# A change to a kernel

A Trainium2 kernel in Tile for eight cores. Each change is traced through the code before it is run; then its result is given, and at the end why.

## The reference

~~~python
import jax, jax.numpy as jnp
from jax import lax
import numpy as np
D_MODEL = 1024
BATCH = 1
SEQ = 512
DEPTH = 1
MIX_WIDTH = D_MODEL
CONV_WIDTH = D_MODEL // 2
CONV_GROUPS = 8
CONV_GROUP_DIM = CONV_WIDTH // CONV_GROUPS
CONV_KSIZE = 31
GMLP_WIDTH = MIX_WIDTH - CONV_WIDTH
GMLP_HEADS = 8
GMLP_HEAD_DIM = GMLP_WIDTH // GMLP_HEADS
CHUNK = 128
N_GROUPS = 4
EXPERTS_PER_GROUP = 8
N_EXPERTS = N_GROUPS * EXPERTS_PER_GROUP
TOP_K_INNER = 2
D_EXPERT = D_MODEL // 4
N_MOD = 6
EPS = 1e-6
kernel_name = "hybrid_conv_gmlp_hmoe_block"
def rms_norm(x, g):
    xf = x.astype(jnp.float32)
    y = xf * lax.rsqrt(jnp.mean(xf * xf, axis=-1, keepdims=True) + EPS)
    return (y * g.astype(jnp.float32)).astype(x.dtype)
def layer_norm(x, g, b):
    xf = x.astype(jnp.float32)
    mu = jnp.mean(xf, axis=-1, keepdims=True)
    var = jnp.mean(jnp.square(xf - mu), axis=-1, keepdims=True)
    y = (xf - mu) * lax.rsqrt(var + EPS)
    return (y * g.astype(jnp.float32) + b.astype(jnp.float32)).astype(x.dtype)
def modulate(h, shift, scale):
    return h * (1 + scale[:, None, :]) + shift[:, None, :]
def conv_module(z, w_dw, b_dw, ln_g, ln_b):
    a, g = jnp.split(z, 2, axis=-1)
    y = a * jax.nn.sigmoid(g)
    y = lax.conv_general_dilated(
        y, w_dw[:, None, :].astype(y.dtype), window_strides=(1,),
        padding=((CONV_KSIZE - 1, 0),),
        dimension_numbers=("NWC", "WIO", "NWC"),
        feature_group_count=CONV_WIDTH) + b_dw
    B, S, _ = y.shape
    y = layer_norm(y.reshape(B, S, CONV_GROUPS, CONV_GROUP_DIM), ln_g, ln_b)
    return jax.nn.silu(y.reshape(B, S, CONV_WIDTH))
def chunked_sgu(z, ln_g, ln_b, w_s, b_s):
    u, v = jnp.split(jax.nn.gelu(z), 2, axis=-1)
    B, S, _ = u.shape
    v = v.reshape(B, S // CHUNK, CHUNK, GMLP_HEADS, GMLP_HEAD_DIM)
    v = layer_norm(v, ln_g, ln_b)
    w = w_s * jnp.tril(jnp.ones((CHUNK, CHUNK), dtype=w_s.dtype))
    mixed = jnp.einsum("hts,bcshd->bcthd", w, v) + b_s.T[None, None, :, :, None]
    return u * mixed.reshape(B, S, GMLP_WIDTH)
def hier_moe(h, w_coarse, b_coarse, w_fine, b_fine, w_gate, w_up, w_down):
    B, S, D = h.shape
    t = h.reshape(B * S, D)
    coarse_p = jax.nn.softmax((t @ w_coarse + b_coarse).astype(jnp.float32), axis=-1)
    grp = jnp.argmax(coarse_p, axis=-1)
    p_grp = jnp.max(coarse_p, axis=-1)
    fine_logits = (jnp.einsum("td,gde->tge", t, w_fine) + b_fine).astype(jnp.float32)
    fine_sel = jnp.take_along_axis(fine_logits, grp[:, None, None], axis=1)[:, 0]
    fine_p = jax.nn.softmax(fine_sel, axis=-1)
    top_v, top_i = lax.top_k(fine_p, TOP_K_INNER)
    top_v = top_v / jnp.sum(top_v, axis=-1, keepdims=True)
    inner = jnp.sum(jax.nn.one_hot(top_i, EXPERTS_PER_GROUP, dtype=jnp.float32) * top_v[..., None], axis=1)
    gates = (jax.nn.one_hot(grp, N_GROUPS, dtype=jnp.float32)[:, :, None]
             * (p_grp[:, None, None] * inner[:, None, :])).reshape(B * S, N_EXPERTS).astype(h.dtype)
    y = jnp.zeros_like(t)
    for e in range(N_EXPERTS):
        hid = jax.nn.silu(t @ w_gate[e]) * (t @ w_up[e])
        y = y + gates[:, e:e + 1] * (hid @ w_down[e])
    return y.reshape(B, S, D)
def setup_float32(seed: int = 0) -> dict:
    key = jax.random.key(0)
    ks = jax.random.split(key, 24)
    f32 = jnp.float32
    L, D = DEPTH, D_MODEL
    n = lambda k, shape, s: jax.random.normal(k, shape, f32) * s
    return {
        "x": n(ks[0], (BATCH, SEQ, D), 1.0),
        "c": n(ks[1], (BATCH, D), 1.0),
        "w_ada": n(ks[2], (L, D, N_MOD * D), 0.5 * D ** -0.5),
        "b_ada": n(ks[3], (L, N_MOD * D), 0.01),
        "g_mix": 1.0 + n(ks[4], (L, D), 0.02),
        "w_in": n(ks[5], (L, D, 2 * MIX_WIDTH), D ** -0.5),
        "conv_w": n(ks[6], (L, CONV_KSIZE, CONV_WIDTH), CONV_KSIZE ** -0.5),
        "conv_b": n(ks[7], (L, CONV_WIDTH), 0.01),
        "conv_ln_g": 1.0 + n(ks[8], (L, CONV_GROUPS, CONV_GROUP_DIM), 0.02),
        "conv_ln_b": n(ks[9], (L, CONV_GROUPS, CONV_GROUP_DIM), 0.01),
        "sgu_ln_g": 1.0 + n(ks[10], (L, GMLP_HEADS, GMLP_HEAD_DIM), 0.02),
        "sgu_ln_b": n(ks[11], (L, GMLP_HEADS, GMLP_HEAD_DIM), 0.01),
        "sgu_w": n(ks[12], (L, GMLP_HEADS, CHUNK, CHUNK), CHUNK ** -0.5),
        "sgu_b": 1.0 + n(ks[13], (L, GMLP_HEADS, CHUNK), 0.1),
        "w_out": n(ks[14], (L, MIX_WIDTH, D), MIX_WIDTH ** -0.5),
        "g_ffn": 1.0 + n(ks[15], (L, D), 0.02),
        "w_coarse": n(ks[16], (L, D, N_GROUPS), D ** -0.5),
        "b_coarse": n(ks[17], (L, N_GROUPS), 0.01),
        "w_fine": n(ks[18], (L, N_GROUPS, D, EXPERTS_PER_GROUP), D ** -0.5),
        "b_fine": n(ks[19], (L, N_GROUPS, EXPERTS_PER_GROUP), 0.01),
        "w_gate": n(ks[20], (L, N_EXPERTS, D, D_EXPERT), D ** -0.5),
        "w_up": n(ks[21], (L, N_EXPERTS, D, D_EXPERT), D ** -0.5),
        "w_down": n(ks[22], (L, N_EXPERTS, D_EXPERT, D), D_EXPERT ** -0.5),
        "g_final": 1.0 + n(ks[23], (D,), 0.02),
    }
def reference_float32(x, c, w_ada, b_ada, g_mix, w_in, conv_w, conv_b, conv_ln_g, conv_ln_b,
              sgu_ln_g, sgu_ln_b, sgu_w, sgu_b, w_out, g_ffn, w_coarse, b_coarse,
              w_fine, b_fine, w_gate, w_up, w_down, g_final):
    c_act = jax.nn.silu(c)
    for l in range(DEPTH):
        mod = c_act @ w_ada[l] + b_ada[l]
        sh1, sc1, gt1, sh2, sc2, gt2 = jnp.split(mod, N_MOD, axis=-1)
        h = modulate(rms_norm(x, g_mix[l]), sh1, sc1)
        z = h @ w_in[l]
        z_conv = z[..., :2 * CONV_WIDTH]
        z_sgu = z[..., 2 * CONV_WIDTH:]
        y_conv = conv_module(z_conv, conv_w[l], conv_b[l], conv_ln_g[l], conv_ln_b[l])
        y_sgu = chunked_sgu(z_sgu, sgu_ln_g[l], sgu_ln_b[l], sgu_w[l], sgu_b[l])
        mix = jnp.concatenate([y_conv, y_sgu], axis=-1) @ w_out[l]
        x = x + gt1[:, None, :] * mix
        h = modulate(rms_norm(x, g_ffn[l]), sh2, sc2)
        x = x + gt2[:, None, :] * hier_moe(h, w_coarse[l], b_coarse[l], w_fine[l], b_fine[l],
                                           w_gate[l], w_up[l], w_down[l])
    return rms_norm(x, g_final)
_drawn_inputs = setup_float32
def setup_float32(seed=0):
    import zlib
    import numpy as np
    out = dict(_drawn_inputs(seed))
    spreads = {}
    factors = {'b_ada': 4.465,
     'g_mix': 7.957,
     'conv_b': 8.0,
     'conv_ln_g': 8.0,
     'conv_ln_b': 64.0,
     'sgu_ln_g': 8.0,
     'sgu_ln_b': 8.0,
     'sgu_b': 3.194,
     'g_ffn': 5.961,
     'b_coarse': 8.0,
     'b_fine': 8.0,
     'g_final': 8.541}
    for name, (base, spread) in spreads.items():
        noise = np.random.default_rng([zlib.crc32(name.encode()), seed]).standard_normal(out[name].shape)
        drawn = base * np.exp(spread * noise) if base else spread * noise
        out[name] = __import__('jax').numpy.asarray(drawn.astype(out[name].dtype))
    for name, factor in factors.items():
        out[name] = (out[name] * factor).astype(out[name].dtype)
    return out
def setup_inputs():
    return {k: jnp.asarray(v).astype(jnp.bfloat16) for k, v in setup_float32(0).items()}
def reference(**inputs):
    out = reference_float32(**{k: v.astype(jnp.float32) for k, v in inputs.items()})
    return jax.tree.map(lambda v: v.astype(jnp.bfloat16), out)
~~~

## The kernel

This version passes the check below. Parts that the changes do not touch are left out, as marked.

~~~python
from concourse import mybir
import concourse.bass as bass
from concourse.replica_groups import get_cc_xor_peer_info
F32 = mybir.dt.float32
BF = mybir.dt.bfloat16
F16 = mybir.dt.float16
ALU = mybir.AluOpType
ACT = mybir.ActivationFunctionType
AX = mybir.AxisListType
GROUPS = [list(range(8))]
ALL8 = ("core_a", "core_b", "hbm")
EPS = 1e-6
W = 96
WIN = (0, 32, 128, 160)
CAP = 64
FULL = 128
WIDE = 1.3359375
def input_shard_spec():
    return {
        "c": (None, ALL8),
        "w_ada": (None, ALL8, None),
        "conv_w": (None, None, ALL8),
# ... lines 23 to 30 left out
def kernel(tc, ins, outs):
    nc = tc.nc
    with tc.sbuf_pool(name="sb", bufs=1) as P, tc.psum_pool(name="ps", bufs=8) as PP:
        with tc.manual_schedule(engines={mybir.EngineType.PE, mybir.EngineType.Activation, mybir.EngineType.DVE, mybir.EngineType.SP}):
            body(tc, nc, P, PP, ins, outs)
def body(tc, nc, P, PP, ins, outs):
    V, A, T, G, SP = nc.vector, nc.scalar, nc.tensor, nc.gpsimd, nc.sync
    def ps(shape, dt=F32):
        return PP.tile(shape, dt, name="ps", tag="p")
    def exchange(dst, src, stream, **pattern):
        with tc.collective(replica_groups=GROUPS, shared_outs=[dst], sems=1, stream=stream) as cc:
            (r,) = cc.sems
            inc = cc.remote_dma_broadcast_einops(dst, src, remote_sem=r, **pattern)
            cc.wait_inc(r, inc, acquire=[dst])
    def after(later, first):
        tc.add_manual_dep(later.ins, first.ins.name, mybir.DependencyInfo(mybir.DependencyClass.Sync, mybir.DependencyReason.DATA), reason="order")
    c_sb = P.tile([128, 1], BF, name="c_sb")
    SP.dma_start(out=c_sb[:], in_=ins["c"][0].unsqueeze(1))
    ada = P.tile([128, 6144], BF, name="ada", tag="t4")
    SP.dma_start(out=ada[:, 0:2048], in_=ins["w_ada"][0, :, 0:2048])
    stA = P.tile([128, 128], BF, name="stA")
    A.dma_start(out=stA[0:48, :], in_=ins["b_ada"][0].rearrange("(a b) -> a b", b=128))
    A.dma_start(out=stA[48:56, :], in_=ins["g_mix"][0].rearrange("(a b) -> a b", b=128))
    x_sb = P.tile([128, 4, 1024], BF, name="x_sb", tag="t1")
# ... lines 55 to 57 left out
    identf = P.tile([128, 128], F32, name="identf")
    V.memset(identf[:], 1.0)
    G.affine_select(out=identf[:], in_=identf[:], pattern=[[1, 128]], compare_op=ALU.is_equal, fill=0.0, base=0, channel_multiplier=-1)
    stB = P.tile([128, 128], BF, name="stB")
    V.memset(stB[:], 0.0)
    stW = P.tile([32, 64], BF, name="stW")
    G.dma_start(out=stW[0:31], in_=ins["conv_w"][0])
    sw = P.tile([128, 128], BF, name="sw")
    G.dma_start(out=sw[:], in_=ins["sgu_w"][0, 0])
    betab = P.tile([128, 64], BF, name="betab")
    G.dma_start(out=betab[:], in_=ins["sgu_ln_b"][0, 0].partition_broadcast(128))
    sb_row = P.tile([1, 128], BF, name="sb_row")
    G.dma_start(out=sb_row[:], in_=ins["sgu_b"][0])
    cb_row = P.tile([1, 64], BF, name="cb_row")
# ... lines 72 to 75 left out
    stC = P.tile([8, 128], BF, name="stC")
    brow = P.tile([1, 36], BF, name="brow")
    gfr = P.tile([64, 1024], BF, name="gfr")
    sg = P.tile([128, 1], F32, name="sg")
# ... lines 80 to 83 left out
    ones = P.tile([128, 128], BF, name="ones")
    V.memset(ones[:], 1.0)
    wz = P.tile([128, 512], BF, name="wz")
    V.memset(wz[:], 0.0)
    def warm(n):
        p = ps([128, 512])
        for i in range(n):
            T.matmul(p[:], lhsT=wz[:, 0:128], rhs=wz[:], start=True, stop=True)
    warm(8)
    mhalf = P.tile([128, 4], F32, name="mhalf")
    V.memset(mhalf[:], -0.5)
    ident = P.tile([128, 128], BF, name="ident")
    V.tensor_copy(out=ident[:], in_=identf[:])
    ca = P.tile([128, 1], F32, name="ca")
    V.tensor_tensor(out=ca[:], in0=sg[:], in1=c_sb[:], op=ALU.mult)
    chl = P.tile([128, 2], BF, name="chl")
    V.tensor_copy(out=chl[:, 0:1], in_=ca[:])
    V.tensor_tensor(out=chl[:, 1:2], in0=ca[:], in1=chl[:, 0:1], op=ALU.subtract)
    stp = ps([128, 56], BF)
    T.transpose(stp[:], stA[0:56, :], ident[0:56, 0:56])
    cols1 = P.tile([128, 56], F32, name="cols1")
    V.tensor_copy(out=cols1[:], in_=stp[:])
    ident16 = P.tile([128, 128], F16, name="ident16")
    V.tensor_copy(out=ident16[:], in_=identf[:])
    ident2 = P.tile([128, 64], F32, name="ident2")
    V.tensor_tensor(out=ident2[:], in0=identf[:, 0:64], in1=identf[:, 64:128], op=ALU.add)
    def partial_mm(lo, n, name):
        p = ps([128, n, 2])
        for m in range(n):
            T.matmul(p[:, m, :], lhsT=ada[:, (lo + m) * 128:(lo + m + 1) * 128], rhs=chl[:], start=True, stop=True)
        return p
    def partial_send(p, n, name, stream):
        mine = P.tile([128, n], F32, name=name + "_mine")
        red = V.tensor_reduce(out=mine[:], in_=p[:], axis=AX.X, op=ALU.add)
        every = P.tile([128, 8, n], F32, name=name + "_every")
        exchange(every[:], mine[:], stream, repeat="R p m -> S p R m")
        return every, red
    def partial_sum(every, lo, n, name):
        mod = P.tile([128, n], F32, name=name)
        V.tensor_reduce(out=mod[:], in_=every[:].rearrange("p r m -> p m r"), axis=AX.X, op=ALU.add)
        V.tensor_tensor(out=mod[:], in0=mod[:], in1=cols1[:, lo:lo + n], op=ALU.add)
        return mod
# ... lines 126 to 129 left out
    wi = P.tile([128, 8, 4, 64], BF, name="wi", tag="u0")
# ... lines 131 to 136 left out
    wrb = P.tile([128, 8, 36], BF, name="wrb")
    wo = P.tile([128, 8, 1024], BF, name="wo", tag="wo")
    wg = P.tile([128, 4, 8, 256], BF, name="wg")
    wu = P.tile([128, 4, 8, 256], BF, name="wu")
    wd = P.tile([128, 4, 2, 1024], BF, name="wd")
# ... lines 142 to 147 left out
        wo_d.append(SP.dma_start(out=wo[64 * h:64 * h + 64], in_=ins["w_out"][0, 512 * h:512 * h + 512].rearrange("(r p) n -> p r n", p=64)))
    for e in range(4):
        ex_d.append(SP.dma_start(out=wg[:, e], in_=ins["w_gate"][0, bass.ds(pid + 8 * e, 1)].rearrange("e (k p) f -> p (e k) f", p=128)))
        ex_d.append(SP.dma_start(out=wu[:, e], in_=ins["w_up"][0, bass.ds(pid + 8 * e, 1)].rearrange("e (k p) f -> p (e k) f", p=128)))
        ex_d.append(SP.dma_start(out=wd[:, e], in_=ins["w_down"][0, bass.ds(pid + 8 * e, 1)].rearrange("e (k p) f -> p (e k) f", p=128)))
    xT = P.tile([128, 8, 512], BF, name="xT", tag="t2")
    ssx = P.tile([128, 4], F32, name="ssx")
    junk = P.tile([128, 2, 1024], BF, name="junk", tag="u1")
    def xsq(a, eng):
        if eng is A:
            A.activation(junk[:, 0, :], x_sb[:, a, :], ACT.Square, scale=1.0 / 32, accum_out=ssx[:, a:a + 1])
        else:
            eng.scalar_tensor_tensor(out=junk[:, 1, :], in0=x_sb[:, a, :], scalar=1.0 / 1024, in1=x_sb[:, a, :], op0=ALU.mult, op1=ALU.mult, accum_out=ssx[:, a:a + 1])
    vx = P.tile([128, 4], F32, name="vx")
    rsx = P.tile([128, 4], F32, name="rsx")
    rsb = P.tile([128, 512], F32, name="rsb")
    def xT_half(h):
        for kk in range(2):
            p = ps([128, 4, 256], BF)
            for j in range(4):
                for a in range(2):
                    T.transpose(p[:, j, a * 128:(a + 1) * 128], x_sb[:, 2 * h + a, (4 * kk + j) * 128:(4 * kk + j + 1) * 128], ident[:])
            if kk:
                A.copy(xT[:, 4 * kk:4 * kk + 4, h * 256:(h + 1) * 256], p[:])
            else:
                V.tensor_copy(out=xT[:, 4 * kk:4 * kk + 4, h * 256:(h + 1) * 256], in_=p[:])
    def x_rs(h):
        c = slice(2 * h, 2 * h + 2)
        V.tensor_scalar(vx[:, c], ssx[:, c], EPS, None, op0=ALU.add)
        return G.tensor_tensor(out=rsx[:, c], in0=vx[:, c], in1=mhalf[:, 0:2], op=ALU.pow)
    def x_rsb(h):
        prb = ps([128, 256])
        for a in range(2):
            T.matmul(prb[:, a * 128:(a + 1) * 128], lhsT=rsx[:, 2 * h + a:2 * h + a + 1].to_broadcast([128, 128]), rhs=identf[:], start=True, stop=True)
        A.copy(rsb[:, 256 * h:256 * h + 256], prb[:])
# ... lines 183 to 192 left out
    s1 = P.tile([128, 8], F32, name="s1")
    V.scalar_tensor_tensor(out=s1[:], in0=mod1[:, 8:16], scalar=1.0, in1=cols1[:, 48:56], op0=ALU.add, op1=ALU.mult)
    sh1 = P.tile([128, 8, 2], BF, name="sh1")
    V.tensor_copy(out=sh1[:, :, 0], in_=mod1[:, 0:8])
    V.tensor_tensor(out=sh1[:, :, 1], in0=mod1[:, 0:8], in1=sh1[:, :, 0], op=ALU.subtract)
    whl = P.tile([128, 8, 2, 256], BF, name="whl", tag="t3")
    wiF = wi[:].rearrange("p k s c -> p k (s c)")
    cz = P.tile([128, 2], F32, name="cz")
    def w_hi(eng, t, k):
        cs = slice(t * 128, (t + 1) * 128)
        if eng is A:
            A.activation(whl[:, k, 0, cs], wiF[:, k, cs], ACT.Copy, scale=s1[:, k:k + 1])
        else:
            V.tensor_scalar(whl[:, k, 0, cs], wiF[:, k, cs], s1[:, k:k + 1], None, op0=ALU.mult)
    def w_lo(eng, t, k):
        cs = slice(t * 128, (t + 1) * 128)
        eng.scalar_tensor_tensor(out=whl[:, k, 1, cs], in0=wiF[:, k, cs], scalar=s1[:, k:k + 1], in1=whl[:, k, 0, cs], op0=ALU.mult, op1=ALU.subtract)
    def w_lo_pool(t):
        cs = slice(t * 128, (t + 1) * 128)
        tmp = P.tile([128, 3, 128], F32, name=f"wtmp{t}")
        G.tensor_tensor(out=tmp[:], in0=wiF[:, 5:8, cs], in1=s1[:, 5:8].unsqueeze(2).to_broadcast([128, 3, 128]), op=ALU.mult)
        G.tensor_tensor(out=whl[:, 5:8, 1, cs], in0=tmp[:], in1=whl[:, 5:8, 0, cs], op=ALU.subtract)
# ... lines 215 to 223 left out
    def zc(t):
        pc = ps([128, 2])
        for k in range(8):
            T.matmul(pc[:], lhsT=wiF[:, k, t * 128:(t + 1) * 128], rhs=sh1[:, k, :], start=(k == 0), stop=(k == 7))
        return pc
    def zmm(t, h, mid=None):
        p = ps([128, 256])
        for k in range(8):
            if k == 2 and mid:
                mid()
            for hl in range(2):
                T.matmul(p[:], lhsT=whl[:, k, hl, t * 128:(t + 1) * 128], rhs=xT[:, k, 256 * h:256 * h + 256], start=(k == 0 and hl == 0), stop=(k == 7 and hl == 1))
        return p
    yc = P.tile([128, 544], F16, name="yc")
    V.memset(yc[:, 0:30], 0.0)
    sgm = P.tile([64, 512], F32, name="sgm")
    gvu = P.tile([128, 512], F32, name="gvu")
    z1 = P.tile([128, 512], F32, name="z1")
    z2 = P.tile([128, 512], F32, name="z2")
    def z1_ev(h, p):
        s = slice(256 * h, 256 * h + 256)
        V.tensor_tensor(out=z1[:, s], in0=p[:], in1=rsb[:, s], op=ALU.mult)
        A.activation(sgm[:, s], z1[64:128, s], ACT.Sigmoid, bias=cz[64:128, 0:1])
    def yc_ev(h):
        s = slice(256 * h, 256 * h + 256)
        V.scalar_tensor_tensor(out=yc[0:64, 30 + 256 * h:286 + 256 * h], in0=z1[0:64, s], scalar=cz[0:64, 0:1], in1=sgm[:, s], op0=ALU.add, op1=ALU.mult)
        V.tensor_copy(out=yc[64:128, 29 + 256 * h:285 + 256 * h], in_=yc[0:64, 30 + 256 * h:286 + 256 * h])
    def z2_ev(h, p):
        s = slice(256 * h, 256 * h + 256)
        V.tensor_tensor(out=z2[:, s], in0=p[:], in1=rsb[:, s], op=ALU.mult)
        A.activation(gvu[:, s], z2[:, s], ACT.Gelu_apprx_tanh, bias=cz[:, 1:2])
# ... lines 255 to 261 left out
    V.tensor_reduce(out=cz[:, 0:1], in_=pc[:], axis=AX.X, op=ALU.add)
    rsx1_i = x_rs(1)
    wt = P.tile([128, 2, 16], F32, name="wt")
    V.memset(wt[:], 0.0)
    V.tensor_copy(out=wt[0:64, 0, :], in_=stw[0:64, 0:31:2])
    V.tensor_copy(out=wt[64:128, 0, 0:15], in_=stw[64:128, 1:31:2])
    V.tensor_copy(out=wt[0:64, 1, 1:16], in_=stw[0:64, 1:31:2])
    V.tensor_copy(out=wt[64:128, 1, :], in_=stw[64:128, 0:31:2])
    dg = P.tile([128, 16, 2, 64], BF, name="dg")
# ... lines 271 to 276 left out
    swm = P.tile([128, 128], BF, name="swm")
# ... lines 278 to 283 left out
    cols2 = P.tile([128, 48], F32, name="cols2")
    V.tensor_copy(out=cols2[:], in_=stq[:, 0:48])
    swT = P.tile([128, 128], BF, name="swT")
    V.tensor_copy(out=swT[:], in_=pw[:])
# ... lines 288 to 299 left out
    b2 = P.tile([128, 128], F32, name="b2")
    V.tensor_copy(out=b2[64:128], in_=pb2[64:128])
    def group_norm(p, out, nm, act=False):
        st = P.tile([128, 2, 6], F32, name="bnst" + nm)
        mv = P.tile([128, 2, 2], F32, name="bnmv" + nm)
# ... lines 305 to 308 left out
        rs = P.tile([128, 2], F32, name="bnrs" + nm)
        ve = P.tile([128, 2], F32, name="bnve" + nm)
        V.tensor_scalar(ve[:], mv[:, :, 1], EPS, None, op0=ALU.add)
        G.tensor_tensor(out=rs[:], in0=ve[:], in1=mhalf[:, 0:2], op=ALU.pow)
        if act:
            nb = P.tile([128, 2], F32, name="bnnb" + nm)
        def apply():
            if act:
                V.scalar_tensor_tensor(out=nb[:], in0=mv[:, :, 0], scalar=-1.0, in1=rs[:], op0=ALU.mult, op1=ALU.mult)
            for a in range(2):
                if act:
                    A.activation(out[:, a, :], p[:, a, :], ACT.Identity, bias=nb[:, a:a + 1], scale=rs[:, a:a + 1])
                else:
                    V.tensor_scalar(out[:, a, :], p[:, a, :], mv[:, a, 0:1], rs[:, a:a + 1], op0=ALU.subtract, op1=ALU.mult)
        return apply
    yT = P.tile([128, 512], F32, name="yT")
    ysend = P.tile([128, 8, 2, 64], BF, name="ysend")
    vh = P.tile([128, 4, 64], F16, name="vh")
    mx = P.tile([128, 4, 128], F32, name="mx")
    ch = P.tile([128, 4, 64], F32, name="ch")
    def v_tr(h):
        pv = ps([128, 2, 64])
        for a in range(2):
            T.transpose(pv[:, a, :], gvu[0:64, (2 * h + a) * 128:(2 * h + a + 1) * 128], identf[0:64, 0:64])
        return pv
    def conv(h):
        pcv = ps([128, 2, 64])
        T.matmul(pcv[:], lhsT=ones[0:1, :], rhs=cb_row[:].unsqueeze(1).to_broadcast([1, 2, 64]), start=True, stop=False)
        for i in range(16):
            c = 256 * h + 2 * i
            T.matmul(pcv[:], lhsT=yc[:, c:c + 256:2], rhs=dg[:, i], start=False, stop=(i == 15))
        return pcv
    def sgu_mm(h):
        pm = ps([128, 2, 128])
        for a in range(2):
            T.matmul(pm[64:128, a, :], lhsT=vh[:, 2 * h + a, :], rhs=swT[:], start=True, stop=True)
        return pm
    def sgu_ev(h, pm):
        s = slice(256 * h, 256 * h + 256)
        V.scalar_tensor_tensor(out=mx[64:128, 2 * h:2 * h + 2], in0=pm[64:128], scalar=cols2[64:128, 31:32],
                               in1=b2[64:128].unsqueeze(1).to_broadcast([64, 2, 128]), op0=ALU.mult, op1=ALU.add)
        mxs = mx[64:128, 2 * h:2 * h + 2].rearrange("p a t -> p (a t)")
        yTv = yT[64:128, s].rearrange("p (s q) -> p s q", s=4)
        hi, lo = ysend[64:128, 4 * h:4 * h + 4, 0, :], ysend[64:128, 4 * h:4 * h + 4, 1, :]
        V.tensor_tensor(out=yT[64:128, s], in0=mxs, in1=gvu[64:128, s], op=ALU.mult)
        V.tensor_tensor(out=hi, in0=mxs.rearrange("p (s q) -> p s q", s=4), in1=gvu[64:128, s].rearrange("p (s q) -> p s q", s=4), op=ALU.mult)
        return lambda E: E.tensor_tensor(out=lo, in0=yTv, in1=hi, op=ALU.subtract)
    def conv_tr(h):
        pct = ps([128, 256])
        for a in range(2):
            T.transpose(pct[0:64, a:256:2], ch[:, 2 * h + a, :], identf[:])
        return pct
    def conv_out(h, pct):
        s = slice(256 * h, 256 * h + 256)
        yTv = yT[0:64, s].rearrange("p (s q) -> p s q", s=4)
        hi, lo = ysend[0:64, 4 * h:4 * h + 4, 0, :], ysend[0:64, 4 * h:4 * h + 4, 1, :]
        A.activation(hi, pct[0:64].rearrange("p (s q) -> p s q", s=4), ACT.Silu, bias=cols2[0:64, 32:33], scale=cols2[0:64, 31:32])
        A.activation(yT[0:64, s], pct[0:64], ACT.Silu, bias=cols2[0:64, 32:33], scale=cols2[0:64, 31:32])
        return lambda E: E.tensor_tensor(out=lo, in0=yTv, in1=hi, op=ALU.subtract)
# ... lines 368 to 370 left out
    V.tensor_reduce(out=cz[:, 1:2], in_=pc[:], axis=AX.X, op=ALU.add)
# ... lines 372 to 374 left out
    wr = P.tile([128, 8, 36], F32, name="wr")
    V.tensor_copy(out=wr[:], in_=wrb[:])
    onesf = P.tile([1, 64], F32, name="onesf")
    V.memset(onesf[:], 1.0)
    browf = P.tile([1, 36], F32, name="browf")
    V.tensor_copy(out=browf[:], in_=brow[:])
# ... lines 381 to 383 left out
    st1 = P.tile([128, 4, 6], F32, name="st1")
    mv1 = P.tile([128, 4, 2], F32, name="mv1")
    for a in range(2):
        V.bn_stats(out=st1[:, a, :], in_=pc1[:, a, :])
    for a in range(2):
        V.bn_stats(out=st1[:, 2 + a, :], in_=pv[0][:, a, :])
    for a in range(4):
        V.bn_aggr(out=mv1[:, a, :], in_=st1[:, a, :])
    ve1 = P.tile([128, 4], F32, name="ve1")
    V.tensor_scalar(ve1[:], mv1[:, :, 1], EPS, None, op0=ALU.add)
    rs1 = P.tile([128, 4], F32, name="rs1")
    G.tensor_tensor(out=rs1[:], in0=ve1[:], in1=mhalf[:, 0:4], op=ALU.pow)
    z2_ev(1, p2b)
    nb1 = P.tile([128, 2], F32, name="nb1")
    V.scalar_tensor_tensor(out=nb1[:], in0=mv1[:, 0:2, 0], scalar=-1.0, in1=rs1[:, 0:2], op0=ALU.mult, op1=ALU.mult)
# ... lines 399 to 402 left out
    pre = P.tile([128, 1], F32, name="pre")
# ... lines 404 to 424 left out
    s2 = P.tile([128, 8], F32, name="s2")
    V.scalar_tensor_tensor(out=s2[:], in0=mod2[:, 16:24], scalar=1.0, in1=cols2[:, 40:48], op0=ALU.add, op1=ALU.mult)
# ... lines 427 to 431 left out
    yr = P.tile([128, 8, 2, 64], BF, name="yr")
    exchange(yr[:], ysend[:], "s1", rearrange="R p S h q -> S p R h q")
    xTo = P.tile([128, 8, 64], F32, name="xTo")
    V.tensor_copy(out=xTo[:], in_=xT[:, :, bass.ds(vpid * 64, 64)])
    x1a = P.tile([128, 8, 64], F32, name="x1a")
    g2b = P.tile([128, 8, 2], BF, name="g2b")
    V.tensor_copy(out=g2b[:, :, 0], in_=mod2[:, 24:32])
    V.tensor_tensor(out=g2b[:, :, 1], in0=mod2[:, 24:32], in1=g2b[:, :, 0], op=ALU.subtract)
    tri = P.tile([128, 128], BF, name="tri")
    G.memset(tri[:], 1.0)
    G.affine_select(out=tri[:], in_=tri[:], pattern=[[1, 128]], compare_op=ALU.is_ge, fill=0.0, base=0, channel_multiplier=-1)
    iota16 = P.tile([128, 256], F16, name="iota16")
    G.iota(iota16[:], pattern=[[1, 256]], base=1, channel_multiplier=0, allow_small_or_imprecise_dtypes=True)
    iotap = P.tile([128, 2], F32, name="iotap")
    G.iota(iotap[:], pattern=[[128, 2]], base=1, channel_multiplier=1, allow_small_or_imprecise_dtypes=True)
    gcst = P.tile([128, 4, 4], F32, name="gcst")
    sgn = P.tile([128, 4, 4], F32, name="sgn")
    rks = P.tile([128, 4, 5], F32, name="rks")
    V.memset(rks[:], -float(CAP))
    rnd = P.tile([128, 1], F32, name="rnd")
    V.memset(rnd[:], 0.0)
    room = P.tile([128, 6], F32, name="room")
    V.memset(room[:, 0:4], WIDE * W + 0.5)
    V.memset(room[:, 4:6], WIDE * 128 + 0.5)
    steps = P.tile([128, 7], F32, name="steps")
# ... lines 457 to 461 left out
    hd = P.tile([128, 4, 2, 128], BF, name="hd")
    V.memset(hd[:], 0.0)
    selq = P.tile([128, 16], F32, name="selq")
    V.tensor_reduce(out=selq[:], in_=identf[:].rearrange("p (r q) -> p q r", q=16), axis=AX.X, op=ALU.add)
    sel = P.tile([128, 4, 64], BF, name="sel")
    V.memset(sel[:], 0.0)
    for i in range(4):
        V.tensor_copy(out=sel[:, i, i:64:4], in_=selq[:])
    x1 = P.tile([128, 8, 64], F32, name="x1")
    at = P.tile([128, 8, 64], F32, name="at")
    ab = P.tile([128, 8, 64], BF, name="ab")
    al = P.tile([128, 4, 64], BF, name="al")
    sq = P.tile([128, 8, 64], BF, name="sq")
    hh = P.tile([128, 2, 4, 512], BF, name="hh")
# ... lines 476 to 485 left out
        sl = slice(m - 1, m + 1)
# ... lines 487 to 512 left out
    def plmm(k):
        T.matmul(pl[:], lhsT=at[:, k, :], rhs=wr[:, k, :], start=False, stop=(k == 7))
    def post(h):
        ha = P.tile([64, 512], BF, name=f"ha{h}")
# ... lines 517 to 531 left out
        def send():
            if h:
                after(A.copy(ha[:], p[:]), gt_i)
            exchange(hh[:, h], ha[:], f"h{h}", repeat="R (q i) d -> S (R q) i d", sizes=dict(i=4))
# ... lines 536 to 540 left out
    rc = P.tile([64, 36], F32, name="rc")
    V.tensor_copy(out=rc[:], in_=prc[:])
    send_h1 = post(1)
    def small(n, name):
        return P.tile([64, n], F32, name=name)
    gt = P.tile([64, 8, 5], F32, name="gt")
    rs2 = small(1, "rs2")
    ve2 = small(1, "ve2")
    V.tensor_scalar(ve2[:], pss[:], EPS, None, op0=ALU.add)
    G.tensor_tensor(out=rs2[:], in0=ve2[:], in1=mhalf[0:64, 0:1], op=ALU.pow)
    L0 = P.tile([64, 36], F32, name="L0")
    V.tensor_copy(out=L0[:], in_=pl[:])
    L = P.tile([64, 36], F32, name="L")
    V.scalar_tensor_tensor(out=L[:], in0=L0[:], scalar=rs2[:], in1=rc[:], op0=ALU.mult, op1=ALU.add)
    V.tensor_copy(out=gt[:, :, 4], in_=rs2[:].to_broadcast([64, 8]))
    Lf = L[:, 4:36].rearrange("p (g e) -> p e g", g=4)
    cm = small(1, "cm")
    V.tensor_reduce(out=cm[:], in_=L[:, 0:4], axis=AX.X, op=ALU.max)
    tops = P.tile([64, 4, 8], F32, name="tops")
    for g in range(2):
        V.max(out=tops[:, g, :], in_=L[:, 4 + 8 * g:12 + 8 * g])
    oh = small(4, "oh")
    oh_i = V.tensor_scalar(oh[:], L[:, 0:4], cm[:], None, op0=ALU.is_equal)
    for g in range(2, 4):
        V.max(out=tops[:, g, :], in_=L[:, 4 + 8 * g:12 + 8 * g])
    fm = P.tile([64, 8, 4], F32, name="fm")
    V.tensor_tensor(out=fm[:], in0=Lf, in1=oh[:].unsqueeze(1).to_broadcast([64, 8, 4]), op=ALU.mult)
    msk = P.tile([64, 8, 4], F32, name="msk")
    V.tensor_tensor(out=msk[:], in0=Lf, in1=tops[:, :, 1].unsqueeze(1).to_broadcast([64, 8, 4]), op=ALU.is_ge)
    fs = small(8, "fs")
    V.tensor_reduce(out=fs[:], in_=fm[:], axis=AX.X, op=ALU.add)
    gt_i = V.tensor_tensor(out=gt[:, :, 0:4], in0=msk[:], in1=oh[:].unsqueeze(1).to_broadcast([64, 8, 4]), op=ALU.mult)
    top = small(8, "top")
    V.max(out=top[:], in_=fs[:])
    gr = P.tile([128, 4, 5], F32, name="gr")
    exchange(gr[:], gt[:], "s3", rearrange="R (q i) S g -> S (R q) i g", sizes=dict(i=4))
    send_h1()
    irs = small(1, "irs")
    V.tensor_tensor(out=irs[:], in0=ve2[:], in1=rs2[:], op=ALU.mult)
    cd = small(4, "cd")
    V.tensor_scalar(cd[:], L[:, 0:4], cm[:], None, op0=ALU.subtract)
    ct = small(4, "ct")
    A.activation(ct[:], cd[:], ACT.Tanh, scale=0.5)
    d21 = small(1, "d21")
    V.tensor_tensor(out=d21[:], in0=top[:, 1:2], in1=top[:, 0:1], op=ALU.subtract)
    t21 = small(1, "t21")
    A.activation(t21[:], d21[:], ACT.Tanh, scale=0.5)
    num = small(4, "num")
    V.tensor_scalar(num[:], ct[:], 1.0, None, op0=ALU.add)
    den = small(4, "den")
    V.tensor_scalar(den[:], ct[:], -1.0, 1.0, op0=ALU.mult, op1=ALU.add)
    V.reciprocal(den[:], den[:])
    sm = small(1, "sm")
    V.scalar_tensor_tensor(out=num[:], in0=num[:], scalar=1.0, in1=den[:], op0=ALU.mult, op1=ALU.mult, accum_out=sm[:])
    for d in ex_d[3:6]:
        after(d, first_wo)
    for d in ex_d[6:8]:
        after(d, gt_i)
    pg = small(1, "pg")
    ph = small(1, "ph")
    w12 = small(2, "w12")
    ia = small(8, "ia")
    ib = small(8, "ib")
    gt2 = P.tile([64, 8, 4], F32, name="gt2")
    mks = P.tile([128, 4, 4], BF, name="mks")
    mk_i = V.tensor_tensor(out=mks[:], in0=gr[:, :, 0:4], in1=sgn[:], op=ALU.mult)
    V.tensor_scalar(ph[:], t21[:], 0.5, 0.5, op0=ALU.mult, op1=ALU.add)
    V.reciprocal(pg[:], sm[:])
    V.tensor_scalar(pg[:], pg[:], irs[:], None, op0=ALU.mult)
    cnt6 = P.tile([128, 4, 6], BF, name="cnt6")
    G.tensor_tensor(out=cnt6[:, :, 0:2], in0=gr[:, :, 0:4:2], in1=gr[:, :, 1:4:2], op=ALU.add)
    G.tensor_scalar(cnt6[:, :, 2:6], gr[:, :, 0:4], WIDE, None, op0=ALU.mult)
    x1h = P.tile([64, 1024], BF, name="x1h")
    x1l = P.tile([64, 1024], BF, name="x1l")
    x1f = P.tile([64, 1024], F32, name="x1f", tag="xg")
# ... lines 616 to 624 left out
    pcn = pc2[:, 16:22]
    T.matmul(pr, lhsT=tri[:], rhs=mks[:], start=True, stop=False)
    for i in range(3):
        T.matmul(pr[:, i + 1:4, :], lhsT=ones[:], rhs=mks[:, i:i + 1, :].to_broadcast([128, 3 - i, 4]), start=False, stop=(i == 2))
    for i in range(4):
        T.matmul(pcn, lhsT=ones[:], rhs=cnt6[:, i, :], start=(i == 0), stop=(i == 3))
    g2row = P.tile([128, 1024], F32, name="g2row", tag="g2")
    for h in range(2):
        p = ps([128, 512])
        for j in range(4):
            for i in range(2):
                T.matmul(p[:, j * 128:(j + 1) * 128], lhsT=g2b[:, 4 * h + j, i:i + 1].to_broadcast([128, 128]), rhs=ident[:], start=(i == 0), stop=(i == 1))
        A.copy(g2row[:, h * 512:(h + 1) * 512], p[:])
    rg = P.tile([128, 4, 4], F32, name="rg")
    V.tensor_tensor(out=rg[:], in0=pr, in1=gcst[:], op=ALU.add)
    V.tensor_tensor(out=rks[:, :, 0:4], in0=pr, in1=mks[:], op=ALU.mult)
    mxc = P.tile([128, 1], F32, name="mxc")
    V.tensor_reduce(out=mxc[:], in_=pcn, axis=AX.X, op=ALU.max)
    V.tensor_tensor(out=rg[:], in0=rg[:], in1=gr[:, :, 0:4], op=ALU.mult)
    rk = P.tile([128, 4], F32, name="rk")
    V.tensor_reduce(out=rk[:], in_=rks[:], axis=AX.X, op=ALU.add)
    V.tensor_tensor(out=w12[:, 1:2], in0=pg[:], in1=ph[:], op=ALU.mult)
    lim = P.tile([128, 1], F32, name="lim")
    V.tensor_scalar(lim[:], mxc[:], FULL + 0.5, 1024.0, op0=ALU.is_le, op1=ALU.mult)
    pos = P.tile([128, 4], F32, name="pos")
    V.tensor_reduce(out=pos[:], in_=rg[:], axis=AX.X, op=ALU.add)
    V.tensor_tensor(out=w12[:, 0:1], in0=pg[:], in1=w12[:, 1:2], op=ALU.subtract)
    rsl = P.tile([128, 4], F32, name="rsl")
    V.scalar_tensor_tensor(out=rsl[:], in0=rk[:], scalar=lim[:], in1=gr[:, :, 4], op0=ALU.is_le, op1=ALU.mult)
    S = P.tile([128, 4, 256], F16, name="S")
    def one_hot(i):
        V.tensor_scalar(S[:, i, :], iota16[:], pos[:, i:i + 1], rsl[:, i:i + 1], op0=ALU.is_equal, op1=ALU.mult)
    one_hot(0)
    V.tensor_scalar(ia[:], fs[:], top[:, 1:2], w12[:, 0:1], op0=ALU.is_gt, op1=ALU.mult)
    one_hot(1)
    V.tensor_scalar(ib[:], fs[:], top[:, 1:2], w12[:, 1:2], op0=ALU.is_equal, op1=ALU.mult)
    one_hot(2)
    V.tensor_tensor(out=ia[:], in0=ia[:], in1=ib[:], op=ALU.add)
    one_hot(3)
    gt2_i = V.tensor_tensor(out=gt2[:], in0=ia[:].unsqueeze(2).to_broadcast([64, 8, 4]), in1=oh[:].unsqueeze(1).to_broadcast([64, 8, 4]), op=ALU.mult)
    for d in ex_d[8:]:
        after(d, gt2_i)
    pos16 = P.tile([128, 4], F16, name="pos16")
    V.scalar_tensor_tensor(out=pos16[:], in0=rk[:], scalar=lim[:], in1=pos[:], op0=ALU.is_le, op1=ALU.mult)
    gg = P.tile([128, 4, 4], F32, name="gg")
    exchange(gg[:], gt2[:], "s4", rearrange="R (q i) S g -> S (R q) i g", sizes=dict(i=4))
    after(G.tensor_tensor(out=x1l[:], in0=x1f[:], in1=x1h[:], op=ALU.subtract), gt2_i)
    X = P.tile([128, 8, 256], BF, name="X", tag="t1")
    def dispatch(between=None):
        for mg in range(2):
            pp = [ps([128, 256]) for _ in range(4)]
            for i, j in [(a, b) for a in range(4) for b in range(4)] if mg == 0 else [(a, b) for b in range(4) for a in range(4)]:
                T.matmul(pp[j][:], lhsT=hh[:, mg, i, j * 128:(j + 1) * 128], rhs=S[:, i, :], start=(i == 0), stop=(i == 3))
            for j in range(4):
                m = 4 * mg + j
                if j % 2:
                    A.activation(X[:, m, :], pp[j][:], ACT.Identity, bias=sh2[:, m:m + 1])
                else:
                    V.tensor_scalar(X[:, m, :], pp[j][:], sh2[:, m:m + 1], None, op0=ALU.add)
            if mg == 0 and between:
                between()
    more = P.tile([128, 1], F32, name="more")
    more_i = P.tile([128, 1], mybir.dt.int32, name="more_i")
    bigc = P.tile([128, 1], F32, name="bigc")
    over = P.tile([128, 7], F32, name="over")
    wc = P.tile([128, 4], F32, name="wc")
    rw = P.tile([128, 6], F32, name="rw")
    tight = P.tile([128, 1], F32, name="tight")
    capx = P.tile([128, 1], F32, name="capx")
    gr16 = P.tile([128, 4, 4], F16, name="gr16")
    gr16_i = []
    def between():
        V.tensor_copy(out=wc[:], in_=pcn[:, 2:6])
        gr16_i.append(V.tensor_copy(out=gr16[:], in_=gg[:]))
    dispatch(between)
    V.tensor_reduce(out=bigc[:], in_=wc[:], axis=AX.X, op=ALU.max)
    V.tensor_scalar(rw[:, 0:4], wc[:], WIDE * CAP, 0.0, op0=ALU.subtract, op1=ALU.max)
    V.tensor_scalar(over[:], steps[:], bigc[:], None, op0=ALU.is_lt)
    V.tensor_tensor(out=rw[:, 4:6], in0=rw[:, 0:4:2], in1=rw[:, 1:4:2], op=ALU.add)
    V.tensor_reduce(out=more[:], in_=over[:], axis=AX.X, op=ALU.add)
    V.tensor_tensor(out=rw[:], in0=rw[:], in1=room[:], op=ALU.is_gt)
    V.scalar_tensor_tensor(out=more[:], in0=lim[:], scalar=1.0, in1=more[:], op0=ALU.is_lt, op1=ALU.mult)
    V.tensor_reduce(out=tight[:], in_=rw[:], axis=AX.X, op=ALU.max)
    V.tensor_scalar(rw[:, 0:1], tight[:], 7.0, 1.0, op0=ALU.mult, op1=ALU.add)
    V.tensor_scalar(capx[:], tight[:], -1024.0, 1024.0 + CAP, op0=ALU.mult, op1=ALU.add)
    V.tensor_tensor(out=more[:], in0=more[:], in1=rw[:, 0:1], op=ALU.min)
    mores = P.tile([128, 8, 1], F32, name="mores")
    exchange(mores[:], more[:], "s5", repeat="R p m -> S p R m")
    yeh = [P.tile([128, 2, 512], BF, name=f"ye{h}", tag=t) for h, t in ((0, "t2"), (1, "ye1"))]
    def gate_up(e):
        p = ps([128, 4, W])
        for t in range(4):
            w = wg if t < 2 else wu
            for k in range(8):
                T.matmul(p[:, t, :], lhsT=w[:, e, k, (t % 2) * 128:(t % 2 + 1) * 128], rhs=X[:, k, WIN[e]:WIN[e] + W], start=(k == 0), stop=(k == 7))
        return p
    sls = [P.tile([128, 2, W], F32, name=f"sl{e}") for e in range(4)]
    ugs = [P.tile([128, 2, W], F32, name=f"ug{e}") for e in range(4)]
    def hidden(e, p):
        sl, ug = sls[e], ugs[e]
        A.activation(sl[:], p[:, 0:2, :], ACT.Silu)
        V.tensor_tensor(out=ug[:], in0=p[:, 2:4, :], in1=grow[:, e:e + 1, :].to_broadcast([128, 2, W]), op=ALU.mult)
        o = WIN[e] % 128
        V.tensor_tensor(out=hd[:, e, :, o:o + W], in0=ug[:], in1=sl[:], op=ALU.mult)
    def down(ye):
        for h, cc in ((0, 0), (0, 1), (1, 0), (1, 1)):
            p = ps([128, 512])
            for j in range(4):
                e, f = 2 * cc + j // 2, j % 2
                T.matmul(p[:], lhsT=hd[:, e, f, :], rhs=wd[:, e, f, h * 512:(h + 1) * 512], start=(j == 0), stop=(j == 3))
            V.tensor_tensor(out=ye[h][:, cc, :], in0=p[:], in1=g2row[:, h * 512:(h + 1) * 512], op=ALU.mult)
    grow = P.tile([128, 4, W], F32, name="grow")
    ST = P.tile([128, 2, 512], BF, name="ST")
    def experts(ST, ye):
        pgr = ps([128, 4, W])
        for e in range(4):
            for i in range(4):
                T.matmul(pgr[:, e, :], lhsT=gr16[:, i, e:e + 1].to_broadcast([128, 128]), rhs=S[:, i, WIN[e]:WIN[e] + W], start=(i == 0), stop=(i == 3))
        A.copy(grow[:], pgr[:])
        pe = gate_up(0)
        ppb = ps([128, 512])
        for i in range(4):
            T.matmul(ppb[:, i * 128:(i + 1) * 128], lhsT=pos16[:, i:i + 1].to_broadcast([128, 128]), rhs=ident16[:], start=True, stop=True)
        for cc in range(2):
            V.tensor_scalar(ST[:, cc, :], ppb[:], iotap[:, cc:cc + 1], None, op0=ALU.is_equal)
        hidden(0, pe)
        for e in range(1, 4):
            hidden(e, gate_up(e))
        down(ye)
    experts(ST[:], yeh)
    V.tensor_reduce(out=more_i[:], in_=mores[:].rearrange("p r m -> p (r m)"), axis=AX.X, op=ALU.max)
    PIECES = ((0, 256), (256, 256), (512, 256), (768, 256))
    yoa = P.tile([128, 4096], BF, name="yoa", tag="t3")
    ysa = [P.tile([128, 2048], BF, name=f"ys{h}", tag=f"u{h}") for h in range(2)]
    yo = [yoa[:, 4 * lo:4 * lo + 4 * n].rearrange("p (i d) -> p i d", i=4) for lo, n in PIECES]
    ys = [ysa[lo // 512][:, 4 * (lo % 512):4 * (lo % 512) + 4 * n].rearrange("p (i d) -> p i d", i=4) for lo, n in PIECES]
    def combine(k, ys, ST, ye, add):
        lo, n = PIECES[k]
        pp = [ps([128, n]) for _ in range(4)]
        if add:
            for i in range(4):
                T.matmul(pp[i][:], lhsT=ident[:], rhs=ys[:, i, :], start=True, stop=False)
        for cc in range(2):
            for i in range(4):
                T.matmul(pp[i][:], lhsT=ST[:, cc, i * 128:(i + 1) * 128], rhs=ye[lo // 512][:, cc, lo % 512:lo % 512 + n], start=(cc == 0 and not add), stop=(cc == 1))
        for i in range(4):
            p = pp[i]
            if i % 2 == k % 2:
                A.copy(ys[:, i, :], p[:])
            else:
                V.tensor_copy(out=ys[:, i, :], in_=p[:])
    for k in range(4):
        combine(k, ys[k], ST[:], yeh, False)
        exchange(yo[k], ys[k], f"y{k}", rearrange="R (S q) i d -> S (R q) i d", sizes=dict(q=16))
    oga = P.tile([128, 4, 4, 256], BF, name="oga", tag="t4")
    after(G.memset(oga[:], 0.0), gr16_i[0])
    op = outs[0][0].rearrange("(a p) d -> p a d", p=128)
    ov = outs[0][0].rearrange("(p i) d -> p i d", i=4)
    xg = P.tile([64, 1024], F32, name="xg", tag="xg")
    fo = P.tile([64, 4, 256], BF, name="fo")
    ss = P.tile([64, 5], F32, name="ss")
    V.memset(ss[:, 4:5], EPS)
    jk = P.tile([64, 2, 512], BF, name="jk")
    s3 = small(1, "s3")
    rs3 = small(1, "rs3")
    def finish(send):
        pp = [ps([64, n]) for _, n in PIECES]
# ... lines 792 to 802 left out
        V.tensor_reduce(out=s3[:], in_=ss[:], axis=AX.X, op=ALU.add)
        G.tensor_tensor(out=rs3[:], in0=s3[:], in1=mhalf[0:64, 0:1], op=ALU.pow)
        V.tensor_tensor(out=xg[:, hs], in0=p[:], in1=gfr[:, hs], op=ALU.mult)
        for k in range(4):
# ... lines 807 to 809 left out
            else:
                V.tensor_scalar(fo[:, k], xg[:, cs], rs3[:], None, op0=ALU.mult)
        send()
    def gather_to_first(stream):
        with tc.collective(replica_groups=GROUPS, shared_outs=[oga[:]], sems=4, stream=stream) as cc:
            for arm in tc.SwitchCoreId([mybir.EngineType.Pool]):
                rank = arm.logical % 8
# ... lines 817 to 819 left out
                for k in range(4):
                    cc.remote_dma(oga[64 * (rank % 2):64 * (rank % 2) + 64, k, rank // 2, :], fo[:, k], remote_sem=cc.sems[k],
                                  pid=peer.peer_pid, routing_id=peer.peer_routing_id, dma_engine_mask=peer.peer_dma_mask)
                if rank == 0:
                    inc = sum(bin(get_cc_xor_peer_info(base + r, r, node_id_4=node).peer_dma_mask).count("1") for r in range(8))
                    for k in range(4):
                        cc.wait_inc(cc.sems[k], inc, acquire=[oga[:, k]])
        for k in range(4):
            SP.dma_start(out=op[:, :, k * 256:(k + 1) * 256], in_=oga[:, k])
    finish(lambda: gather_to_first("o"))
    rounds = nc.values_load(more_i[0:1, 0:1], min_val=0, max_val=7, skip_runtime_bounds_check_because="a sum of seven comparisons is within 0 and 7")
    with tc.If(rounds):
        with tc.For_i(0, rounds) as _:
            sg4 = P.tile([128, 4], F32, name="sg4")
            b4 = P.tile([128, 4], F32, name="b4")
            V.tensor_reduce(out=sg4[:], in_=mks[:], axis=AX.X, op=ALU.add)
            V.tensor_tensor(out=rg[:], in0=gr[:, :, 0:4], in1=gcst[:], op=ALU.mult)
            V.tensor_reduce(out=b4[:], in_=rg[:], axis=AX.X, op=ALU.add)
            t4 = P.tile([128, 4], F32, name="rrank")
            V.tensor_scalar(t4[:], rk[:], rnd[:], None, op0=ALU.subtract)
            v4 = P.tile([128, 4], F32, name="v4")
            V.tensor_scalar(v4[:], t4[:], 1.0, None, op0=ALU.is_ge)
            V.scalar_tensor_tensor(out=v4[:], in0=t4[:], scalar=capx[:], in1=v4[:], op0=ALU.is_le, op1=ALU.mult)
            V.scalar_tensor_tensor(out=v4[:], in0=lim[:].to_broadcast([128, 4]), scalar=1.0, in1=v4[:], op0=ALU.is_lt, op1=ALU.mult)
            V.tensor_tensor(out=pos[:], in0=t4[:], in1=sg4[:], op=ALU.mult)
            V.tensor_tensor(out=pos[:], in0=pos[:], in1=b4[:], op=ALU.add)
            V.tensor_tensor(out=pos[:], in0=pos[:], in1=v4[:], op=ALU.mult)
            for i in range(4):
                V.tensor_scalar(S[:, i, :], iota16[:], pos[:, i:i + 1], gr[:, i, 4:5], op0=ALU.is_equal, op1=ALU.mult)
            V.tensor_copy(out=pos16[:], in_=pos[:])
            dispatch()
            experts(ST[:], yeh)
            for k in range(4):
                combine(k, ys[k], ST[:], yeh, True)
            V.tensor_tensor(out=rnd[:], in0=rnd[:], in1=capx[:], op=ALU.add)
        for k in range(4):
            exchange(yo[k], ys[k], f"y{k}", rearrange="R (S q) i d -> S (R q) i d", sizes=dict(q=16))
        finish(lambda: gather_to_first("o2"))
~~~

## The check

Each version is built for the chip and then run in the instruction-level simulator with its race detector on. The run must end, and the outputs must be finite and agree with the reference within bounds. A version can fail by a data race, a semaphore race, a deadlock, NaN or inf, wrong values, a read of memory that it has not written, or a refusal by the build. The simulator fills memory that was never written with NaN and refuses most reads of bytes that still belong to an earlier tile. Tile gives a tile its slot at its first write; tiles of one tag take their slots in the order in which the code first writes them, while other ready work may be reordered; a deadlock over slots is found when the kernel is built.

## Change 1, to the kernel above

~~~diff
--- before.py
+++ after.py
@@ -688,14 +688,16 @@
     bigc = P.tile([128, 1], F32, name="bigc")
     over = P.tile([128, 7], F32, name="over")
     wc = P.tile([128, 4], F32, name="wc")
+    gsum = P.tile([128, 4], F32, name="gsum")
     rw = P.tile([128, 6], F32, name="rw")
     tight = P.tile([128, 1], F32, name="tight")
     capx = P.tile([128, 1], F32, name="capx")
-    gr16 = P.tile([128, 4, 4], F16, name="gr16")
+    gr16 = P.tile([128, 4], F16, name="gr16")
     gr16_i = []
     def between():
         V.tensor_copy(out=wc[:], in_=pcn[:, 2:6])
-        gr16_i.append(V.tensor_copy(out=gr16[:], in_=gg[:]))
+        V.tensor_reduce(out=gsum[:], in_=gg[:], axis=AX.X, op=ALU.add)
+        gr16_i.append(V.tensor_copy(out=gr16[:], in_=gsum[:]))
     dispatch(between)
     V.tensor_reduce(out=bigc[:], in_=wc[:], axis=AX.X, op=ALU.max)
     V.tensor_scalar(rw[:, 0:4], wc[:], WIDE * CAP, 0.0, op0=ALU.subtract, op1=ALU.max)
@@ -719,13 +721,11 @@
                 T.matmul(p[:, t, :], lhsT=w[:, e, k, (t % 2) * 128:(t % 2 + 1) * 128], rhs=X[:, k, WIN[e]:WIN[e] + W], start=(k == 0), stop=(k == 7))
         return p
     sls = [P.tile([128, 2, W], F32, name=f"sl{e}") for e in range(4)]
-    ugs = [P.tile([128, 2, W], F32, name=f"ug{e}") for e in range(4)]
     def hidden(e, p):
-        sl, ug = sls[e], ugs[e]
+        sl = sls[e]
         A.activation(sl[:], p[:, 0:2, :], ACT.Silu)
-        V.tensor_tensor(out=ug[:], in0=p[:, 2:4, :], in1=grow[:, e:e + 1, :].to_broadcast([128, 2, W]), op=ALU.mult)
         o = WIN[e] % 128
-        V.tensor_tensor(out=hd[:, e, :, o:o + W], in0=ug[:], in1=sl[:], op=ALU.mult)
+        V.tensor_tensor(out=hd[:, e, :, o:o + W], in0=p[:, 2:4, :], in1=sl[:], op=ALU.mult)
     def down(ye):
         for h, cc in ((0, 0), (0, 1), (1, 0), (1, 1)):
             p = ps([128, 512])
@@ -733,21 +733,19 @@
                 e, f = 2 * cc + j // 2, j % 2
                 T.matmul(p[:], lhsT=hd[:, e, f, :], rhs=wd[:, e, f, h * 512:(h + 1) * 512], start=(j == 0), stop=(j == 3))
             V.tensor_tensor(out=ye[h][:, cc, :], in0=p[:], in1=g2row[:, h * 512:(h + 1) * 512], op=ALU.mult)
-    grow = P.tile([128, 4, W], F32, name="grow")
-    ST = P.tile([128, 2, 512], BF, name="ST")
+    grow = P.tile([128, 512], F32, name="grow")
+    ST = P.tile([128, 2, 512], F16, name="ST")
     def experts(ST, ye):
-        pgr = ps([128, 4, W])
-        for e in range(4):
+        pe = gate_up(0)
+        hidden(0, pe)
+        pgr = ps([128, 512])
+        ppb = ps([128, 512])
+        for p, v in ((pgr, gr16), (ppb, pos16)):
             for i in range(4):
-                T.matmul(pgr[:, e, :], lhsT=gr16[:, i, e:e + 1].to_broadcast([128, 128]), rhs=S[:, i, WIN[e]:WIN[e] + W], start=(i == 0), stop=(i == 3))
+                T.matmul(p[:, i * 128:(i + 1) * 128], lhsT=v[:, i:i + 1].to_broadcast([128, 128]), rhs=ident16[:], start=True, stop=True)
         A.copy(grow[:], pgr[:])
-        pe = gate_up(0)
-        ppb = ps([128, 512])
-        for i in range(4):
-            T.matmul(ppb[:, i * 128:(i + 1) * 128], lhsT=pos16[:, i:i + 1].to_broadcast([128, 128]), rhs=ident16[:], start=True, stop=True)
         for cc in range(2):
-            V.tensor_scalar(ST[:, cc, :], ppb[:], iotap[:, cc:cc + 1], None, op0=ALU.is_equal)
-        hidden(0, pe)
+            V.scalar_tensor_tensor(out=ST[:, cc, :], in0=ppb[:], scalar=iotap[:, cc:cc + 1], in1=grow[:], op0=ALU.is_equal, op1=ALU.mult)
         for e in range(1, 4):
             hidden(e, gate_up(e))
         down(ye)
~~~

### Trace

**Step 1. The hunks in order.**
- Hunk 1a: new tile `gsum` [128,4] F32, 16 bytes per partition, default tag, bufs=1.
- Hunk 1b: `gr16` goes from [128,4,4] F16 to [128,4] F16. `between()` now does a `tensor_reduce` of `gg` over its last axis into `gsum`, then copies `gsum` into `gr16`.
- Hunk 2: `ugs` (4 tiles of 768 bytes) is removed. `hidden` multiplies PSUM `p[:, 2:4, :]` by `sl` straight into `hd`, and the multiply by `grow` is gone.
- Hunk 3: `grow` goes from [128,4,96] to [128,512] F32 (1536 to 2048 bytes). `ST` goes from BF to F16.
- Hunk 4: in `experts`, `gate_up(0)` and `hidden(0)` come first. `pgr` is now [128,512] F32, one full bank, filled by broadcasting `gr16` columns against `ident16` instead of against `S`. `ST` is now `(ppb == iotap) * grow`.

**Step 2. Space and slots.** SBUF loses 3072 bytes from `ugs` and gains 512 for `grow` and 16 for `gsum`, while `gr16` shrinks. Net use falls, so no sum is needed. PSUM tiles share tag "p" with 8 slots of one bank. In `experts` the first writes are `pe` (1536 bytes), `pgr` (2048) and `ppb` (2048), then three more `gate_up` tiles and four `down` tiles. `pe` is read by Activation and DVE in `hidden(0, pe)`, `pgr` by `A.copy(grow[:], pgr[:])`, and `ppb` by both `ST` ops. None of these readers depends on a later allocation, so no slot cycle shows here.

**Step 3. Operand legality.** The new `hidden` multiply has `p` in PSUM and `sl` in SBUF. The new `scalar_tensor_tensor` has `ppb` in PSUM, `grow` in SBUF and the pointer scalar `iotap` in SBUF. The Trainium skill's PSUM page allows a VectorE instruction at most one tensor input from PSUM and excludes pointer scalars from that count. Both instructions hold one, and both outputs go to SBUF. In `combine`, F16 `ST` as lhsT meets BF `ye` as rhs. The same kind of mix, BF `hh` against F16 `S`, already stands in `dispatch`, with both operands two bytes wide.

**Step 4. Who writes the new names.** `gsum` is written whole by the reduce before the copy reads it. `gr16` is written in `between()` during `dispatch`, ahead of `experts`. `grow` has all 512 columns copied from `pgr`, and the four matmuls at `i*128` fill that bank, each with start=True on its own 128 columns. A later start clears bits in the bank, not data, and nothing accumulates after, so all four blocks survive. In the repeat loop `dispatch()` passes no `between`, and `gr16` keeps its first value, which is per token and does not change by round. `hd` outside the windows is zero from `V.memset(hd[:], 0.0)`. No unwritten read appears.

**Step 5. Is the sum over g the right gate per token?** `gt2[tok, e, g] = ia * oh`, and `oh` selects one group. `exchange(gg[:], gt2[:], "s4", ...)` delivers to core S the slice e = S, so `gg[tok, :]` has at most one nonzero g (ties aside). The sum is that single entry. Down projection is linear, so moving a row gate from `hd` to `ST` keeps the algebra, provided that the gate value and the expert selection are both preserved. The next steps test these two.

**Step 6. Is the moved value the gate?** `irs = ve2 * rs2` with `rs2 = ve2 ** -0.5`, so `irs = 1/rs2`. The unchanged line `V.tensor_scalar(pg[:], pg[:], irs[:], None, op0=ALU.mult)` puts that into `pg`, and hence into `w12`, `ia`, `ib`, `gt2` and `gg`. `gg` therefore holds gate/rs2.

In the old code `pgr` was the product of `gr16` with `S`. `S` holds `rsl`, which is `gr[:, :, 4]`, and that is `rs2` from `V.tensor_copy(out=gt[:, :, 4], in_=rs2[:]...)`. Thus gate/rs2 times rs2 gave the gate. The new `pgr` uses `ident16`, whose diagonal is 1. So `grow[tok] = gate/rs2`, and `ST` carries gate/rs2.

Does `X` compensate? `X = hh·S + sh2`, with `S` still carrying rs2, so `X` is the normalised activation, unchanged. Nothing divides later: `ye` is `p * g2row`, and `combine` only copies the sum. Each token's expert output is scaled by 1/rs2, the rms of x1. That row is x plus gt1 times a mix built from LayerNorm gains near 8, so its rms varies and lies away from 1. The expert term is added to x1 before the final norm, so the norm does not remove the factor.

**Step 7. Does each slot still see only its own expert?** `WIN = (0, 32, 128, 160)` and W = 96. Expert 0 covers slots 0 to 95 and expert 1 slots 32 to 127; experts 2 and 3 cover 128 to 223 and 160 to 255. `down` with cc=0 accumulates `hd[:, 0, f, :]` and `hd[:, 1, f, :]` into one `p`.

The old `grow[e, slot]` was zero where the slot's token had another group, since `gr16[:, i, e]` was zero there. The new `hd` has no such mask. For a token of expert 0 in slot 40, both experts compute a hidden vector from `X[:, k, 40]`, and `p` holds both down projections. `ST` has one gate per token and cannot separate them.

Slots 0 to 31 and 96 to 127 have one expert and stay clean. The mean load is 512·2/32 = 32 tokens per expert, so experts above the mean place tokens in the shared slots 32 to 95, whichever end each fills from (the lines filling `gcst` and `sgn` are left out). This adds a second error on those rows.

**Step 8. Empty slots and overflow.** Empty slots now carry nonzero `hd` from `sh2` alone, but `pos16` is 0 for unplaced tokens while `iotap` starts at 1, and no token points at an empty slot. `ST` drops them. gate/rs2 was already held in F16 in the passing `gr16`, so F16 `ST` gives no new infinity.

**Step 9. Ordering.** Every new access is a tile access that the framework tracks: `A.copy(grow)` to the DVE reads, PE writes of `ppb` to the same reads, and `gr16` from DVE to PE. `after(G.memset(oga[:], 0.0), gr16_i[0])` still finds one entry. No semaphore line changes, and the parts of `finish` left out are untouched.

**Step 10. Weighing.** The run should build and end. The factor 1/rs2 from step 6 reaches every routed token on every schedule and ranks first; the lost expert mask of step 7 comes second. Both give finite numbers, so the forecast is a comparison failure on values.

Verdict before the run: it gives wrong values (chance of passing: 3 in 100).

### Result

The version gave wrong values.

~~~text
AssertionError: relative error 7.775118e-01 > 2e-2
assert 0.7775118321867006 < 0.02
~~~

## Trying a fix

Steps 6 and 7 found both halves: `ST` carries gate/rs2, and `hd` lost its expert mask, hence 7.775e-01 against 2e-2. The repair multiplies `hd` by `gr`'s 0/1 flags gathered through `S`: rs2 at the owner's slots, zero elsewhere. The gate stays in `ST`.

~~~diff
--- before.py
+++ after.py
@@ -694,7 +694,9 @@
     capx = P.tile([128, 1], F32, name="capx")
     gr16 = P.tile([128, 4], F16, name="gr16")
+    gm16 = P.tile([128, 4, 4], F16, name="gm16")
     gr16_i = []
     def between():
         V.tensor_copy(out=wc[:], in_=pcn[:, 2:6])
+        V.tensor_copy(out=gm16[:], in_=gr[:, :, 0:4])
         V.tensor_reduce(out=gsum[:], in_=gg[:], axis=AX.X, op=ALU.add)
         gr16_i.append(V.tensor_copy(out=gr16[:], in_=gsum[:]))
@@ -725,4 +727,5 @@
         sl = sls[e]
         A.activation(sl[:], p[:, 0:2, :], ACT.Silu)
+        V.tensor_tensor(out=sl[:], in0=sl[:], in1=ownr[:, e:e + 1, :].to_broadcast([128, 2, W]), op=ALU.mult)
         o = WIN[e] % 128
         V.tensor_tensor(out=hd[:, e, :, o:o + W], in0=p[:, 2:4, :], in1=sl[:], op=ALU.mult)
@@ -735,6 +738,12 @@
             V.tensor_tensor(out=ye[h][:, cc, :], in0=p[:], in1=g2row[:, h * 512:(h + 1) * 512], op=ALU.mult)
     grow = P.tile([128, 512], F32, name="grow")
+    ownr = P.tile([128, 4, W], F32, name="ownr")
     ST = P.tile([128, 2, 512], F16, name="ST")
     def experts(ST, ye):
+        pow_ = ps([128, 4, W])
+        for e in range(4):
+            for i in range(4):
+                T.matmul(pow_[:, e, :], lhsT=gm16[:, i, e:e + 1].to_broadcast([128, 128]), rhs=S[:, i, WIN[e]:WIN[e] + W], start=(i == 0), stop=(i == 3))
+        A.copy(ownr[:], pow_[:])
         pe = gate_up(0)
         hidden(0, pe)
~~~

At an owned slot `hd` carries rs2 and `ST` carries gate/rs2, whose product is the gate; a slot of the neighbouring expert gets zero. The added 1536 bytes of `ownr` and 32 of `gm16` stay below the 3072 that `ugs` freed, even with `grow` larger. The extra PSUM tile has one reader, `A.copy(ownr[:], pow_[:])`, which depends on no later allocation, so no slot cycle arises. The rounding of `ye` before the gate and of `ST` in F16 is the remaining risk, and small against 2e-2. Chance of passing: 91 in 100.

The patched version passed the check.

The run confirms that the patch cures the faults, though neither half was tested alone and the patched version was not run on a chip. The gate stays in `ST`. Given up are the single multiply in `hidden`, which again has two, and the start of `experts` with `gate_up(0)`: sixteen matmuls through `S` precede it again. The repeat loop calls the same `experts`, so no other printed place needs mending.

## Why change 1 failed

The rule is arithmetic: an operand that is replaced takes all its factors with it, its zeros included. Before the change, `S` brought `rs2` from `gr[:, :, 4]`, which cancelled `irs`, and the zeros of `gr16` by expert kept the overlapping windows apart before `down` added two experts into one `p`. `ident16` brings no `rs2`; `gsum` adds the experts into one value per token, and `hidden` no longer multiplies by `grow`, so those zeros are gone too.

The message does not separate the two faults, and neither alone was run. A chip would compute the same wrong formula (not run).

The trace in hindsight. The forecast was right. Step 6 decided it by following `irs` into `gg` and finding that `ident16` no longer supplies `rs2`; step 7 found the second fault, the lost expert mask. The patched version supplies both through `ownr`. Step 7 worked around the left-out filling of `gcst` and `sgn`, and the patch does not depend on which end each expert fills from. The results settle that the changed version builds and ends with wrong values and that the patched one passes; the share of each fault in the error stays open.

To carry over. When a scale factor or mask moves from one matrix to another in a kernel like this, list every factor the old operand carried, including its zeros, and find where each one is now applied.
